# A change to a kernel

A Trainium2 kernel in raw Bass. Each change is traced through the code before it is run; then its result is given, and at the end why.

## The inputs

From the reference program:

~~~python
D_MODEL = 1024
BATCH = 1
SEQ = 128
DEPTH = 1
DEC_BATCH = 1
DEC_SEQ = 512
PAST_LEN = 128
F32 = jnp.float32
GRID_W = 64
D_MIX = 512
A_HEADS = 8
A_HD = 64
A_LORA_W = 64
A_LORA_A = 64
A_LORA_G = 128
B_HEADS = 8
B_HD = 64
WIN_R = 8
WIN_C = 16
C_GROUP = 16
C_GROUPS = D_MIX // C_GROUP
C_STATE = 64
N_EXPERTS = 64
TOP_K = 8
N_GROUPS = 8
TOPK_GROUPS = 4
D_EXPERT = 128
D_SHARED = 128
ROUTED_SCALE = 2.5
LN_EPS = 1e-5
GN_EPS = 64e-5
NEG = -1e30
Q_BLOCK = 128
DN_ALPHA = (2 * DEPTH) ** 0.25
DN_BETA = (8 * DEPTH) ** -0.25
A_COLS = 3 * D_MIX + 2 * A_LORA_W + 2 * A_LORA_A + A_LORA_G
IN_COLS = A_COLS + 3 * D_MIX + D_MIX + 3 * D_MODEL
kernel_name = 'hybrid_rwkv7_natten_s5_moe_diffusion_step'
~~~

## The kernel

This version passes the check below. Parts that the changes do not touch are left out, as marked.

~~~python
import itertools
from contextlib import ExitStack
import concourse.bass as bass
from concourse import mybir
from concourse.alu_op_type import AluOpType as ALU
F32 = mybir.dt.float32
F32R = mybir.dt.float32r
I32 = mybir.dt.int32
U32 = mybir.dt.uint32
ACT = mybir.ActivationFunctionType
AX = mybir.AxisListType
ds = bass.ds
P = 128
D = 1024
KT = D // P
TS, TP = 512, 128
N = TS + TP
NT = N // P
MIX = 512
MT = MIX // P
HEADS, HD = 8, 64
ACOLS = 3 * MIX + 2 * 64 + 2 * 64 + 128
RT = ACOLS // P
QCOL, KCOL, VCOL, UCOL, GCOL = ACOLS, ACOLS + MIX, ACOLS + 2 * MIX, ACOLS + 3 * MIX, ACOLS + 4 * MIX
# ... lines 25 to 62 left out
        eng.wait_ge(sem, v)
G_N, G_CH, G_ST = 32, 16, 64
GP = G_N // 2
CH = 8
NCS, NCP = TS // CH, TP // CH
NC = NCS + NCP
TWO_PI_HI, TWO_PI_LO = 6.28125, 0.0019353071795864769
ROUND = 12582912.0
R_T, K_T, V_T, LW_T, LA_T, LG_T = 0, MT, 2 * MT, 3 * MT, 3 * MT + 1, 3 * MT + 2
LEVELS = 7
U_R, U_KK, U_SIG, U_KD, U_BD = 0, 1, 2, 4, 6
# ... lines 74 to 81 stand in the diff
LATE_TAU = dict(zip(LATE_TAU, (range(e - n, e) for n, e in zip(LATE_TAU.values(), itertools.accumulate(LATE_TAU.values())))))
AT_TAU = {5: (0, 0), 6: (0, 1), 7: (0, 2), 8: (0, 3), 13: (1, 0), 14: (1, 1), 15: (1, 2), 16: (1, 3)}
NORM_TAU = {19: (0, 1), 20: (2, 3)}
LORA_TAU = {21: (0, 1, 2), 22: (3, 4, 5), 23: (6, 7, 8), 24: (9, 10, 11), 25: (12, 13), 26: (14, 15)}
KP_TAU = {RT + 1 + q: q for q in range(MT)}
VT_TAU = {21 + t: t for t in range(NT)}
ST_TAU = 17
def s5_powers(pw, sign, d):
    step = 1 if d == 0 else -1
    return [pw[:, c, ::step, sign, d].rearrange("p e j -> p j e").unsqueeze(3).to_broadcast([P, GP, CH, G_CH]) for c in range(2)]
def s5_cmul(eng, link, out_re, out_im, xr, xi, yr, yi, t, negate_im=False):
    eng.tensor_tensor(out_re, xr, yr, ALU.mult)
    link(eng.tensor_tensor(t, xi, yi, ALU.mult))
    yield
# ... lines 96 to 99 left out
    yield
    if negate_im:
        link(eng.scalar_tensor_tensor(out_im, out_im, -1.0, t, ALU.mult, ALU.subtract))
    else:
        link(eng.tensor_tensor(out_im, out_im, t, ALU.add))
    yield
def front_phase(nc, m, a):
    with ExitStack() as ctx:
        def sb(name, shape, dt=F32):
            return ctx.enter_context(nc.sbuf_tensor(name, shape, dt))
        def pb(name, shape):
# ... lines 111 to 117 stand in the diff
        nb, zs = sb("rw_nb", [P, 2, ZW - 2]), sb("rw_zs", [P, 2, ZW - 2])
        prow = nb[0:NPCOL, 0, 0:P]
        blk = sb("rw_blk", [P, P])
        tx, ty = sb("rw_tx", [P, P], I32), sb("rw_ty", [P, P], I32)
        mu2, ka1 = sb("rw_mu2", [P, 2, RT]), sb("rw_ka1", [P, MT])
        ps_s, ps_p = pb("ps_s", [P, 2, 512]), pb("ps_p", [P, 2, 512])
        ps_ad = pb("ps_ad", [P, 512])
        px = [pb(f"ps_x{i}", [P, 512]) for i in range(3)]
        s_in = sb("rw_sin", [HD, 2, HEADS, HD])
        s5c = ctx.enter_context(ExitStack())
        def s5b(name, shape):
            return s5c.enter_context(nc.sbuf_tensor(name, shape, F32))
        atd = s5b("s5_at", [P, 2, GP, CH, G_CH])
        vtd = s5b("s5_vt", [P, 2, GP, CH, G_CH])
        tmp_d, tmp_p = s5b("s5_tmpd", [P, GP, CH, G_CH]), s5b("s5_tmpp", [P, GP, CH, G_CH])
        pt = tmp_d[:].rearrange("p j t h -> p (j t h)")[:, 0:512].rearrange("p (a i c d j) -> p a i c d j", a=2, i=4, c=2, d=2)
        xs = s5b("s5_xs", [P, NT * D])
        x_sb = xs[:].rearrange("p (t d) -> p t d", t=NT)
        tt = xs[:, 0:G_N * P].rearrange("p (g q) -> p g q", g=G_N)
        at_more = s5b("s5_atx", [P, 2, 512])
        at_st = [xs[:, G_N * P + b * 512:G_N * P + (b + 1) * 512] for b in range(2)] + [at_more[:, b] for b in range(2)]
        rows = s5b("s5_rows", [P, P])
        crow = s5b("s5_crow", [P, 2, 2, P])
# ... lines 141 to 149 stand in the diff
        w2, a2 = sb("rw_w2", [P, MIX]), sb("rw_a2", [P, MIX])
        sg, bds = sb("rw_sg", [P, 4, N]), sb("rw_bd", [P, 2, N])
        vts = sb("rw_vt", [P, 2, MIX])
        lgs = sb("rw_lg", [P, N])
        vst = sb("zv_st", [P, 2, MIX])
        kp_sb = sb("kp_sb", [P, MIX])
        adr = zst[0:2, :, 0:512]
        cm, cmT = sb("ad_cm", [P, 64]), sb("ad_cmT", [64, P])
        sb("ad_under", [P, PART_UNDER])
        part = sb("ad_part", [P, 2, 2, 2 * P])
        pc, a8 = m.pc, m.a8
        (m.s_c, m.s_x, m.s_b0, m.s_b1, m.s_w0, m.s_w1, m.s_w2, m.s_w3, m.s_a0, m.s_a1, m.s_ident, m.s_pcol_mm, m.s_pcol,
         m.s_silu, m.s_ada, m.s_mod, m.s_xt_mm, m.s_ht, m.s_z_mm, m.s_z_act, m.s_z_dve, m.s_ad_mm, m.s_z_out0,
         m.s_z_out1, m.s_pad, m.s_mu, m.s_nb, m.s_zs, m.s_sh, m.s_kp_mm, m.s_kp, m.s_kp_out, m.s_v_mm, m.s_v_sb, m.s_v_out0,
         m.s_v_out1, m.s_nv_out, m.s_cm, m.s_cm_mm, m.s_cmT, m.s_cm_out, m.s_late, m.s_part, m.s_adr, m.s_adt, m.s_cc, m.s_cc_mm, m.s_ht2) = sems(
            nc, m, "s_c s_x s_b0 s_b1 s_w0 s_w1 s_w2 s_w3 s_a0 s_a1 s_ident s_pcol_mm s_pcol s_silu s_ada s_mod s_xt_mm s_ht "
            "s_z_mm s_z_act s_z_dve s_ad_mm s_z_out0 s_z_out1 s_pad s_mu s_nb s_zs s_sh s_kp_mm s_kp s_kp_out s_v_mm "
            "s_v_sb s_v_out0 s_v_out1 s_nv_out s_cm s_cm_mm s_cmT s_cm_out s_late s_part s_adr s_adt s_cc s_cc_mm s_ht2")
        (m.s_p5, m.s_p5c, m.s_d5, m.s_p5b, m.s_p5_mm, m.s_c5_mm, m.s_pc, m.s_csb, m.s_dt, m.s_sin, m.s_exps, m.s_dve5,
         m.s_pl5, m.s_bb, m.s_msk0, m.s_msk, m.s_vt, m.s_at, m.s_at_mm, m.s_at_sb, m.s_at_o0, m.s_at_o1, m.s_at_o2, m.s_at_o3, m.s_t_mm, m.s_tm,
         m.s_t_sb, m.s_vt_out, m.s_tt_out) = sems(
            nc, m, "s_p5 s_p5c s_d5 s_p5b s_p5_mm s_c5_mm s_pc s_csb s_dt s_sin s_exps s_dve5 s_pl5 s_bb s_msk0 s_msk s_vt "
            "s_at s_at_mm s_at_sb s_at_o0 s_at_o1 s_at_o2 s_at_o3 s_t_mm s_tm s_t_sb s_vt_out s_tt_out")
        (m.r_w, m.r_st, m.r_pool, m.r_blk, m.r_lev, m.r_st_mm, m.r_sm, m.r_act, m.r_kk, m.r_sq, m.r_n_mm, m.r_rt, m.r_dve,
         m.r_kkn, m.r_lora, m.r_mm, m.r_sg, m.r_bd, m.r_kd, m.r_v_mm, m.r_v_sb, m.r_v_o0, m.r_v_o1, m.r_o0, m.r_o1, m.r_o2,
         m.r_o3, m.r_bo0, m.r_bo1, m.r_spill, m.r_km) = sems(
            nc, m, "r_w r_st r_pool r_blk r_lev r_st_mm r_sm r_act r_kk r_sq r_n_mm r_rt r_dve r_kkn r_lora r_mm r_sg r_bd r_kd "
            "r_v_mm r_v_sb r_v_o0 r_v_o1 r_o0 r_o1 r_o2 r_o3 r_bo0 r_bo1 r_spill r_km")
        land_b, land_w, land_a = [m.s_b0, m.s_b1], [m.s_w0, m.s_w1, m.s_w2, m.s_w3], [m.s_a0, m.s_a1]
        z_out, v_out, at_out = [m.s_z_out0, m.s_z_out1], [m.s_v_out0, m.s_v_out1], [m.s_at_o0, m.s_at_o1, m.s_at_o2, m.s_at_o3]
        vt_out, sg_out, bd_out = [m.r_v_o0, m.r_v_o1], [m.r_o0, m.r_o1, m.r_o2, m.r_o3], [m.r_bo0, m.r_bo1]
        w_ada_t = a["w_ada"].rearrange("(k p) n -> p k n", p=P)
# ... lines 182 to 187 stand in the diff
            return kind, f, d
        def overlay_free(eng):
            eng.wait_ge(m.s_tt_out, 16)
            eng.wait_ge(m.s_vt_out, 64)
            for n in range(4):
                eng.wait_ge(at_out[n], 16 * 4)
        def last_z_out(tau):
            return 16 * ((tau - RT) // 2 + 1)
        def out_lora(sp, n):
            kind, f, d = lora(n)
            if kind == 0:
# ... lines 199 to 205 left out
        with nc.Block() as block:
            @block.sync
            def _(sp):
                def tile_in(i):
                    if i < NZ:
# ... lines 211 to 222 left out
                        sp.wait_ge(m.s_ada, j - 1)
                    sp.dma_start(w_ada[:, j % 2], w_ada_t[:, :, ts512(j)]).then_inc(land_b[j % 2], 16)
                    for t in ((), (0, 1), (2,), (3, 4))[j]:
                        x_in(t)
                for i in range(4):
                    tile_in(i)
                sp.dma_start(s_in[:], a["state_rwkv"].rearrange("d h v k -> v d h k")).then_inc(m.r_st, 16)
                for j in range(2):
                    ada_in(j)
                for tau in range(NZ):
                    for n in LORA_TAU.get(tau - 1, ()):
# ... lines 234 to 240 stand in the diff
                    if tau - 1 in AT_TAU:
                        d, j4 = AT_TAU[tau - 1]
                        for c in range(2):
                            n = 8 * d + 2 * j4 + c
                            sp.wait_ge(m.s_at_sb, n + 1)
                            sp.dma_start(m.at_dram[c, d, :, 512 * j4:512 * j4 + 512], at_st[n % 4]).then_inc(at_out[n % 4], 16)
                    if tau == 5 or tau == 13:
                        d = tau // 10
                        sp.wait_ge(m.s_vt, d + 1)
                        for c in range(2):
                            sp.dma_start(m.vt_dram[c, d], vtd[:, c].rearrange("p j t h -> p (j t h)")).then_inc(m.s_vt_out, 16)
# ... lines 252 to 260 left out
                    if tau == 18:
                        sp.wait_ge(m.s_sh, RT)
                        sp.dma_start(m.u_dram[U_R], zr[:, R_T:R_T + MT, 0:N]).then_inc(m.r_spill, 16)
                    if tau == 22:
                        sp.wait_ge(m.r_kkn, MT)
                        sp.dma_start(m.u_dram[U_KK], kk[:]).then_inc(m.r_spill, 16)
                        sp.wait_ge(m.r_lora, 2)
                        sp.dma_start(m.lg_dram, lgs[:]).then_inc(m.r_spill, 16)
                    if tau - 1 in VT_TAU:
                        t = VT_TAU[tau - 1]
                        sp.wait_ge(m.r_v_sb, t + 1)
                        sp.dma_start(m.vtok_dram[t], vts[:, t % 2]).then_inc(vt_out[t % 2], 16)
# ... lines 273 to 282 stand in the diff
                    for j in LATE_TAU.get(NZ + t, ()):
                        if j + 2 < ADA_LATE:
                            sp.wait_ge(m.s_late, j + 1)
                            ada_in(j + 2)
                    sp.wait_ge(m.s_v_sb, t + 1)
                    sp.dma_start(m.zv_dram[t], vst[:, t % 2]).then_inc(v_out[t % 2], 16)
                sp.dma_start(a["new_v"].rearrange("h t d -> t h d"),
                             vst[:, (NT - 1) % 2].rearrange("p (h d) -> p h d", h=HEADS)).then_inc(m.s_nv_out, 16)
                sp.wait_ge(m.s_kp, 1)
# ... lines 292 to 299 stand in the diff
                sp.wait_ge(vt_out[1], 16 * (NT // 2))
                for r in range(4):
                    sp.wait_ge(sg_out[r], 16 * 4)
                for r in range(2):
                    sp.wait_ge(bd_out[r], 16 * 4)
                sp.wait_ge(m.r_spill, 48)
                sp.wait_ge(m.s_nv_out, 16)
                sp.wait_ge(m.s_kp_out, 16)
                sp.wait_ge(m.s_cm_out, 16)
            @block.gpsimd
            def _(pool):
# ... lines 311 to 320 left out
                for c, name in enumerate(("s5_b_re", "s5_b_im")):
                    for e in range(2):
                        pool.dma_start(b_sb[e * G_ST:(e + 1) * G_ST, c],
                                       a[name].rearrange("(j e) p h -> e p j h", e=2)[e]).then_inc(m.s_p5b, 16)
                for c, name in enumerate(("s5_c_re", "s5_c_im")):
                    for j in range(GP):
                        pool.dma_start(crow[(j % 8) * G_CH:(j % 8 + 1) * G_CH, c, j // 8, :].rearrange("h (e p) -> h e p", e=2),
                                       a[name][2 * j:2 * j + 2].rearrange("e h p -> h e p")).then_inc(m.s_p5c, 16)
                G.memset(msk[:], 1.0).then_inc(m.s_msk0, 1)
                pool.wait_ge(m.s_msk0, 1)
                G.affine_select(out=msk[:, 0], in_=msk[:, 0], compare_op=ALU.is_ge, fill=0.0, base=15,
                                pattern=[[16, CH], [0, G_CH]], channel_multiplier=-1)
                G.affine_select(out=msk[:, 1], in_=msk[:, 1], compare_op=ALU.is_ge, fill=0.0, base=0,
                                pattern=[[-16, CH], [0, G_CH]], channel_multiplier=1).then_inc(m.s_msk, 1)
# ... lines 335 to 350 left out
                def table(d):
                    dn = s5_powers(pw, 1, d)
                    b = [bb[:, r, d].unsqueeze(2).to_broadcast([P, GP, CH, G_CH]) for r in range(2)]
# ... lines 354 to 356 left out
                for tau in range(1, RT + 1):
                    pool.wait_ge(m.s_z_act, tau)
                    pool.wait_ge(m.s_z_dve, tau)
# ... lines 360 to 375 left out
            def _(pe):
                mm, turn = nc.tensor.matmul, nc.tensor.transpose
                def z_tile(tau):
                    r, b = tau % 4, tau % 2
                    pe.wait_ge(land_w[r], 16 * (tau // 4 + 1))
                    if tau >= 2:
                        pe.wait_ge(m.s_z_act, tau - 1)
                        pe.wait_ge(m.s_z_dve, tau - 1)
                    for k in range(KT):
                        if tau == 0:
                            pe.wait_ge(m.s_ht, k + 1)
                        mm(ps_s[:, b, :], w_in[:, r, k, :], hT[:, k, 0:TS], start=(k == 0), stop=(k == KT - 1))
# ... lines 388 to 391 left out
                    for k in range(KT):
                        last = mm(ps_p[:, b, 0:TP], w_in[:, r, k, :], hT[:, k, TS:N], start=(k == 0), stop=(k == KT - 1))
# ... lines 394 to 487 left out
                for tau in range(NZ):
# ... lines 489 to 515 left out
                    if tau in KP_TAU:
                        q = KP_TAU[tau]
                        pe.wait_ge(m.s_z_dve, tau)
                        if q == 0:
                            pe.wait_ge(m.s_at_sb, 16)
                        turn(px[2][:, q * P:(q + 1) * P], zst[:, (tau - 1) % 2, TS:N], m.ident[:]).then_inc(m.s_kp_mm, 1)
# ... lines 522 to 531 left out
                for i in range(NZ, NZ + NV):
                    pe.wait_ge(land_w[i % 4], 16 * (i // 4 + 1))
                for t in range(NT):
                    if t < 2:
                        pe.wait_ge(m.s_z_act, NZ)
                    else:
                        pe.wait_ge(m.s_v_sb, t - 1)
                    for k in range(KT):
                        last = mm(ps_s[:, t % 2, :].rearrange("p (r c) -> p r c", r=4), hT[:, k, t * P:(t + 1) * P], w_in[:, :, k, :],
                                  start=(k == 0), stop=(k == KT - 1))
                    last.then_inc(m.s_v_mm, 1)
                    ada_late(NZ + t - 1)
# ... lines 544 to 547 left out
            def _(act):
# ... lines 549 to 566 left out
                act.wait_ge(m.s_sin, 1)
                A(w[:, 4], w[:, 0], ACT.Exp)
                A(w[:, 5], w[:, 0], ACT.Exp, scale=-1.0)
                A(w[:, 6], w[:, 2], ACT.Sin)
                A(w[:, 7], w[:, 3], ACT.Sin).then_inc(m.s_exps, 1)
                for j in range(2, 4):
                    ada_evict(j)
                act.wait_ge(m.s_mod, 1)
                for k in range(KT):
                    act.wait_ge(m.s_xt_mm, k + 1)
                    A(hT[:, k, 0:TS], px[k % 2][:], ACT.Identity, scale=m.modT[:, 1, k, 0:1],
# ... lines 578 to 584 stand in the diff
                    if tau == 0:
                        act.wait_ge(m.s_pad, 1)
                    A(z_parts(tau)[0], ps_s[:, tau % 2, :], ACT.Identity).then_inc(m.s_z_act, 1)
                def at_evict(n):
                    act.wait_ge(m.s_at_mm, n + 1)
                    if n >= 4:
                        act.wait_ge(at_out[n % 4], 16 * (n // 4))
                    if n == 0:
                        act.wait_ge(m.s_xt_mm, KT)
                    A(at_st[n % 4], px[2][:], ACT.Identity).then_inc(m.s_at_sb, 1)
                def squared(f):
# ... lines 596 to 614 left out
                for tau in range(NZ):
# ... lines 616 to 618 left out
                    if 1 <= tau <= RT:
                        act.wait_ge(m.s_z_act, tau)
                        act.wait_ge(m.s_z_dve, tau)
# ... lines 622 to 630 left out
                    if tau == ST_TAU:
                        act.wait_ge(m.s_sh, RT)
# ... lines 633 to 660 left out
            def _(dve):
# ... lines 662 to 668 left out
                V.tensor_scalar(mu2[:, 0], m.pcol[:, mu0:mu0 + RT], -1.0, 1.0, ALU.mult, ALU.add)
                V.tensor_scalar(mu2[:, 1], m.pcol[:, mu0:mu0 + RT], 0.5, None, ALU.mult)
# ... lines 671 to 707 left out
                V.tensor_copy(a8[:, 0, :, 0], pw[:, 0, CH - 1, 0])
                V.tensor_copy(a8[:, 0, :, 1], pw[:, 0, CH - 1, 0])
                V.tensor_scalar(a8[:, 1, :, 0], pw[:, 1, CH - 1, 0], -1.0, None, ALU.mult)
                V.tensor_copy(a8[:, 1, :, 1], pw[:, 1, CH - 1, 0])
# ... lines 712 to 725 left out
                for d in range(2):
                    g = [w[:, r, d].unsqueeze(2).to_broadcast([P, GP, G_CH]) for r in (10, 12)]
                    for _ in s5_cmul(V, link, bb[:, 0, d], bb[:, 1, d], b_sb[:, 0], b_sb[:, 1], g[0], g[1], tmp_d[:, :, 0]):
# ... lines 729 to 736 left out
                for k in range(KT):
                    dve.wait_ge(m.s_xt_mm, k + 1)
                    o = px[2][:, 0:P] if k % 2 == 0 else ps_p[:, 1, 0:P]
                    V.tensor_scalar(hT[:, k, TS:N], o, m.modT[:, 1, k, 1:2], m.modT[:, 0, k, 1:2], ALU.mult, ALU.add).then_inc(m.s_ht2, 1)
                for c0, c1 in ((0, ZS), (ZS + TS, ZP), (ZP + TP, ZW)):
                    last = V.memset(zr[:, 0:RT, c0:c1], 0.0)
                last.then_inc(m.s_pad, 1)
                def table(d):
                    up = s5_powers(pw, 0, d)
                    c = [c_sb[:, r].unsqueeze(2).to_broadcast([P, GP, CH, G_CH]) for r in range(2)]
                    yield from s5_cmul(V, link, vtd[:, 0], vtd[:, 1], c[0], c[1], up[0], up[1], tmp_d[:], True)
                first, second = table(0), table(1)
                dve.wait_ge(m.r_blk, 1)
                llink = Chain(dve, m.r_lev)
                llink(V.tensor_tensor(tx[:], tx[:], ty[:], ALU.bitwise_xor))
                def level(j):
                    llink(V.tensor_single_scalar(ty[:], tx[:], j, ALU.logical_shift_right))
                    llink(V.tensor_scalar(m.lev[:, 0, j], ty[:], 1.0, -1.0 if j == 0 else 1.0, ALU.is_equal, ALU.mult))
                    V.tensor_tensor(m.lev[:, 1, j], m.lev[:, 0, j], m.smask[:, 1], ALU.mult)
# ... lines 756 to 762 stand in the diff
                    V.tensor_copy(z_parts(tau)[1], ps_p[:, tau % 2, 0:TP]).then_inc(m.s_z_dve, 1)
                def shift(i):
                    t = ZA[i]
                    dve.wait_ge(m.s_nb, i + 1)
                    dve.wait_ge(m.s_zs, i + 1)
                    V.scalar_tensor_tensor(zr[:, t, 0:TS], nb[:, i % 2, 0:TS], mu2[:, 1, t:t + 1], zs[:, i % 2, 0:TS],
                                           ALU.mult, ALU.add)
                    V.scalar_tensor_tensor(zr[:, t, TS:N], nb[:, i % 2, ZP - 1:ZP - 1 + TP], mu2[:, 1, t:t + 1],
                                           zs[:, i % 2, ZP - 1:ZP - 1 + TP], ALU.mult, ALU.add).then_inc(m.s_sh, 1)
                def masked(d, j4):
                    i = 4 * d + j4
                    mk = msk[:, d].rearrange("p t h -> p (t h)").unsqueeze(1).to_broadcast([P, 4, P])
# ... lines 775 to 779 left out
                    for e in range(2):
# ... lines 781 to 784 left out
                        else:
                            dve.wait_ge(m.s_t_sb, 2 * i + e)
                            link(V.tensor_tensor(tm2[:], x, mk, ALU.mult))
                            V.tensor_tensor(o, o, tm2[:], ALU.add).then_inc(m.s_t_sb, 1)
# ... lines 789 to 827 left out
                for tau in range(NZ):
# ... lines 829 to 831 left out
                    if 2 <= tau < RT + 2:
# ... lines 833 to 837 left out
                    if 1 <= tau <= 4:
                        if tau == 1:
                            dve.wait_ge(m.s_c5_mm, 1)
                            V.tensor_copy(c_sb[:], px[2][:].rearrange("p (c j h) -> p c j h", c=2, h=G_CH)).then_inc(m.s_csb, 1)
# ... lines 842 to 863 left out
                for n in LORA_TAU[NZ - 1]:
                    keys(n)
                for t in range(NT):
                    sum_rows(NZ + t)
                dve.wait_ge(m.s_ad_mm, ADA_LATE // 2)
                V.tensor_tensor(cm[:].rearrange("p (j c) -> p j c", c=2), ps_ad[:, 32:96].rearrange("p (j c) -> p j c", c=2),
                                m.pcol[:, b0 + 16:b0 + 48].unsqueeze(2).to_broadcast([P, ADA_LATE, 2]), ALU.add).then_inc(m.s_cm, 1)
                dve.wait_ge(m.s_cm_mm, 1)
                V.tensor_copy(cmT[:], px[0][0:64, 0:P]).then_inc(m.s_cmT, 1)
        nc.all_engine_barrier()
def s5_scan(nc, m, a):
    NSL = 2 * NC
    with ExitStack() as ctx:
# ... lines 877 to 890 stand in the diff
        ps_u = pb("ps_5u", [P, 2, 4, P])
        ps_z = pb("ps_5z", [P, 4, 4, P])
        u_sb = sb("s5_u", [P, G_N, NC])
        ut = sb("s5_ut", [P, MT, P * CH])
        ps_g = pb("ps_5g", [P, 2, 512])
        zz = sb("s5_zz", [P, 2, GP, NSL])
        x = sb("s5_x", [P, 2, GP, NSL])
        xw = sb("s5_xw", [P, 3, 2, 2, GP])
        fin = sb("s5_fin", [P, 2, 2, GP])
        finT = zz[0:G_ST, 0, 0, 0:P]
# ... lines 901 to 915 stand in the diff
                for c in range(2):
                    for d in range(2):
                        sp.dma_start(vt[:, c, d].rearrange("p j t h -> p (j t h)"), m.vt_dram[c, d]).then_inc(m.s_lt, 16)
                for t in range(GT_S5):
                    sp.wait_ge(m.g5_mm, t + 1)
                    gate_weights(nc, m, a, sp, t + GATE_RING)
                    sp.wait_ge(m.g5_sg, t + 1)
                    sp.dma_start(m.g_dram[t], gs[:, t % 2]).then_inc(g5_out[t % 2], 16)
                for b in range(2):
# ... lines 925 to 931 stand in the diff
                    for q in range(4):
                        last = nc.tensor.transpose(ps_u[0:NC, n % 2, q, :], yc[:, n // 2, 4 * (n % 2) + q:N:CH], m.ident[:])
                    last.then_inc(m.s_ut_mm, 1)
                pe.wait_ge(m.s_ut_sb, 8)
                for n in range(8):
                    if n >= 2:
                        pe.wait_ge(m.s_u_sb, n - 1)
                    for q in range(4):
                        g = 4 * n + q
                        last = nc.tensor.transpose(ps_u[:, n % 2, q, 0:NC], ut[0:NC, g // 8, (g % 8) * P:(g % 8 + 1) * P],
# ... lines 942 to 950 stand in the diff
                        for e in range(2):
                            last = nc.tensor.matmul(ps_z[e * G_ST:(e + 1) * G_ST, n % 4, j, 0:NC],
                                                    atT[:, c, d, 4 * j4 + j, e * G_ST:(e + 1) * G_ST],
                                                    u_sb[:, 2 * (4 * j4 + j) + e, :], start=True, stop=True)
                    last.then_inc(m.s_zz_mm, 1)
                for t in range(GT_S5):
                    o = ps_gate[t % 2]
                    pe.wait_ge(m.g_land[t % GATE_RING], 16 * (t // GATE_RING + 1))
                    if t >= 2:
                        pe.wait_ge(m.g5_sg, t - 1)
                    for k in range(KT):
                        w = m.g_w[:, t % GATE_RING, k, :]
                        nc.tensor.matmul(o[:, 0, :], w, m.hT[:, k, 0:TS], start=(k == 0), stop=(k == KT - 1))
                        last = nc.tensor.matmul(o[:, 1, 0:TP], w, m.hT[:, k, TS:N], start=(k == 0), stop=(k == KT - 1))
                    last.then_inc(m.g5_mm, 1)
            @block.scalar
            def _(act):
                for n in range(8):
                    act.wait_ge(m.s_ut_mm, n + 1)
                    by_group = ut[0:NC, n // 2].rearrange("c (g s h) -> c s g h", g=8, s=CH)[:, 4 * (n % 2):4 * (n % 2) + 4]
                    nc.scalar.activation(by_group, ps_u[0:NC, n % 2].rearrange("c s (g h) -> c s g h", g=8),
                                         ACT.Identity).then_inc(m.s_ut_sb, 1)
                for n in range(8):
                    act.wait_ge(m.s_u_mm, n + 1)
                    nc.scalar.activation(u_sb[:, 4 * n:4 * n + 4, :], ps_u[:, n % 2, :, 0:NC], ACT.Identity).then_inc(m.s_u_sb, 1)
                for n in range(16):
                    c, d, j4 = n // 8, n // 4 % 2, n % 4
                    act.wait_ge(m.s_zz_mm, n + 1)
                    nc.scalar.activation(zz[:, c, 4 * j4:4 * j4 + 4, d * NC:(d + 1) * NC], ps_z[:, n % 4, :, 0:NC],
                                         ACT.Identity).then_inc(m.s_zz_sb, 1)
# ... lines 981 to 988 left out
            def _(dve):
# ... lines 990 to 993 left out
                V.memset(two(x, NCS, NSL - 1), 0.0).then_inc(m.s_x5, 1)
                dve.wait_ge(m.s_x5, 1)
                dve.wait_ge(m.s_zz_sb, 16)
                def step(n, s0, s1, o):
                    V.tensor_tensor(xw[:, 0], two(x, s0, s1), two(zz, s0, s1), ALU.add).then_inc(m.s_x5, 1)
                    dve.wait_ge(m.s_x5, n + 1)
                    V.tensor_tensor(xw[:, 1], xw[:, 0], a8[:, 0], ALU.mult)
                    V.tensor_tensor(xw[:, 2], xw[:, 0, :, ::-1], a8[:, 1], ALU.mult).then_inc(m.s_x5, 1)
                    dve.wait_ge(m.s_x5, n + 2)
                    V.tensor_tensor(o, xw[:, 1], xw[:, 2], ALU.add).then_inc(m.s_x5, 1)
                    dve.wait_ge(m.s_x5, n + 3)
# ... lines 1005 to 1012 left out
        flat = atT[:].rearrange("p c d j q -> p (c d j q)")
        y_f = flat[:, G_N * NC:G_N * NC + MT * N].rearrange("p (k n) -> p k n", k=MT)
        glu_w = flat[:, 5120:5120 + MT * MIX].rearrange("p (k n) -> p k n", k=MT)
        def by_token(j4, e):
            return ut[0:NC, j4].rearrange("c (t g h) -> c g t h", t=CH, g=8)[:, e:8:2]
        def y_out(j4, e):
            return ps_z[0:NC, 2 * (j4 % 2) + e].rearrange("c g (t h) -> c g t h", t=CH)
        with nc.Block() as block:
            @block.sync
            def _(sp):
                sp.dma_start(glu_w, a["s5_w_glu"].rearrange("(k p) n -> p k n", p=P)).then_inc(m.s_glu_w, 16)
                sp.wait_ge(m.s_yc5, MT)
                sp.dma_start(m.y_dram[2], yc[:]).then_inc(m.s_sp5, 16)
# ... lines 1026 to 1033 left out
            def _(pe):
                nc.tensor.transpose(ps_g[0:G_ST, 0, 0:P], fin[:].rearrange("p c d j -> p (c d j)"), m.ident[:]).then_inc(m.s_fin_mm, 1)
                pe.wait_ge(m.s_lt, 80)
                def outputs(j4):
                    if j4 >= 2:
                        pe.wait_ge(m.s_y5_sb, j4 - 1)
# ... lines 1040 to 1044 left out
                    for j in range(4):
                        for d in range(2):
                            for c in range(2):
                                for e in range(2):
                                    pr = slice(e * G_ST, (e + 1) * G_ST)
                                    last = nc.tensor.matmul(ps_z[0:NC, 2 * (j4 % 2) + e, j, :], x[pr, c, 4 * j4 + j, d * NC:(d + 1) * NC],
                                                            vt[pr, c, d, 4 * j4 + j].rearrange("p t h -> p (t h)"), start=False,
                                                            stop=(j == 3 and d == 1 and c == 1))
                                    if j == 3 and d == 1 and c == 1:
                                        last.then_inc(m.s_y5_mm, 1)
                def turned(f):
                    pe.wait_ge(m.s_y5_sb, f + 1)
                    pe.wait_ge(m.s_wt_sb, f + 1)
                    if f:
                        pe.wait_ge(m.s_f5_sb, 2 * f)
                    for t in range(CH):
                        last = nc.tensor.transpose(ps_u[:, t // 4, t % 4, 0:NC], ut[0:NC, f, t * P:(t + 1) * P],
                                                   m.ident[0:NC, 0:NC])
                    last.then_inc(m.s_f5_mm, 1)
# ... lines 1064 to 1069 left out
                pe.wait_ge(m.s_ge5, MT)
                pe.wait_ge(m.s_fin_sb, 1)
                for f in range(MT):
                    if f:
                        pe.wait_ge(m.s_glu_sb, f)
# ... lines 1075 to 1078 left out
                    last.then_inc(m.s_glu_mm, 1)
            @block.vector
            def _(dve):
# ... lines 1082 to 1084 left out
                def evict(j4):
                    dve.wait_ge(m.s_y5_mm, 2 * j4 + 2)
                    V.tensor_copy(by_token(j4, 0), y_out(j4, 0)).then_inc(m.s_y5_sb, 1)
                def features(f):
                    dve.wait_ge(m.s_f5_mm, f + 1)
                    for b in range(2):
                        o = y_f[:, f].rearrange("p (c t) -> p t c", t=CH)[:, 4 * b:4 * b + 4]
                        u = yc[:, f].rearrange("p (c t) -> p t c", t=CH)[:, 4 * b:4 * b + 4]
# ... lines 1093 to 1095 left out
                        V.tensor_tensor(o, o, ps_u[:, b, :, 0:NC], ALU.add).then_inc(m.s_f5_sb, 1)
# ... lines 1097 to 1101 left out
                for f in range(MT):
                    dve.wait_ge(m.s_glu_sb, f + 1)
                    V.tensor_tensor(yc[:, f], yc[:, f], y_f[:, f], ALU.mult).then_inc(m.s_yc5, 1)
            @block.scalar
            def _(act):
                def evict(j4):
                    act.wait_ge(m.s_y5_mm, 2 * j4 + 2)
                    nc.scalar.activation(by_token(j4, 1), y_out(j4, 1), ACT.Identity).then_inc(m.s_wt_sb, 1)
                def gelu(f):
                    act.wait_ge(m.s_f5_sb, 2 * f + 2)
                    nc.scalar.activation(y_f[:, f], y_f[:, f], ACT.Gelu_apprx_tanh).then_inc(m.s_ge5, 1)
# ... lines 1113 to 1120 left out
                for f in range(MT):
                    act.wait_ge(m.s_glu_mm, f + 1)
                    nc.scalar.activation(yc[:, f, 0:TS], ps_g[:, 0, :], ACT.Sigmoid, bias=m.pcol[:, b0 + f:b0 + f + 1])
                    nc.scalar.activation(yc[:, f, TS:N], ps_g[:, 1, 0:TP], ACT.Sigmoid,
                                         bias=m.pcol[:, b0 + f:b0 + f + 1]).then_inc(m.s_glu_sb, 1)
GT = 3 * D // P
GT_S5 = 8
GATE_RING = 3
def gate_weights(nc, m, a, eng, t):
    eng.dma_start(m.g_w[:, t % GATE_RING], a["w_in_t"][:, :, GCOL + t * P:GCOL + (t + 1) * P]).then_inc(m.g_land[t % GATE_RING], 16)
FILL_START = "GGGGAGGGGA"
FILL_GRAM, FILL_LAST, FILL_TURNED, FILL_MID, FILL_LEVEL = "GA", "G", "AG", "GA", "A"
FILL_RHS, FILL_SOLVE, FILL_STATE, FILL_NEXT = "G", "G", "GA", "GA"
def rwkv_phase(nc, m, a):
# ... lines 1135 to 1141 stand in the diff
        rwkv_finish(nc, m, a)
class Lane:
    def __init__(self, attn, gate):
        self.turn = {"A": attn, "G": gate}
    def __call__(self, pattern):
        for x in pattern:
            next(self.turn[x], None)
    def rest(self):
        self("AG" * (2 * NT))
def gate_lane(nc, m, a, ctx):
    hT, w, land, WR = m.hT, m.g_w, m.g_land, GATE_RING
# ... lines 1153 to 1176 left out
    def pe_lane(pe):
        for t in range(GT_S5, GT):
# ... lines 1179 to 1181 left out
            for ks in PIECES:
                for k in ks:
                    nc.tensor.matmul(ps_s[:], w[:, t % WR, k, :], hT[:, k, 0:TS], start=(k == 0), stop=(k == KT - 1))
                    last = nc.tensor.matmul(ps_p[:, 0:TP], w[:, t % WR, k, :], hT[:, k, TS:N], start=(k == 0), stop=(k == KT - 1))
# ... lines 1186 to 1200 left out
def attention_lane(nc, m, a, ctx):
# ... lines 1202 to 1204 left out
    def sb(name, shape):
        return ctx.enter_context(nc.sbuf_tensor(name, shape, F32))
    y_tok = sb("at_y", [P, NT, MIX])
# ... lines 1208 to 1216 left out
    turn_sb = [p_sb[:, 0:MIX].rearrange("p (q c) -> p q c", q=MT), pT[:, 0:MIX].rearrange("p (q c) -> p q c", q=MT)]
    ps_x, ps_y = (ctx.enter_context(nc.psum_tensor(x, [P, 512], F32)) for x in ("ps_ax", "ps_ay"))
    rpb_dram = nc.dram_tensor("rpb_dram", [HEADS * NDR, 127], F32)
# ... lines 1220 to 1229 left out
    def pair_in(eng, q):
# ... lines 1231 to 1233 left out
        eng.dma_start(zq[:, b], m.z_dram[q]).then_inc(land[b], 16)
        eng.dma_start(zk[:, b], m.z_dram[MT + q]).then_inc(land[b], 16)
# ... lines 1236 to 1409 left out
def rwkv_units(nc, m, a):
# ... lines 1411 to 1413 left out
    with ExitStack() as ctx:
        def sb(name, shape):
            return ctx.enter_context(nc.sbuf_tensor(name, shape, F32))
# ... lines 1417 to 1427 left out
        ktok, btok = sb("rc_ktok", [P, MIX]), sb("rc_btok", [P, MIX])
# ... lines 1429 to 1454 left out
        def vh(n, h):
            return m.vt[:, chunk(n), h * HD:(h + 1) * HD]
        with nc.Block() as block:
            @block.sync
            def _(sp):
# ... lines 1460 to 1470 left out
                sp.dma_start(m.vt[:], m.vtok_dram.rearrange("t p c -> p t c")).then_inc(m.c_vt, 16)
# ... lines 1472 to 1834 left out
def rwkv_finish(nc, m, a):
    with ExitStack() as ctx:
        def sb(name, shape):
            return ctx.enter_context(nc.sbuf_tensor(name, shape, F32))
        ya = sb("rf_ya", [P, MT, N])
        g2 = sb("rf_g2", [P, MIX])
        gg_ = sb("rf_gng", [P, MIX])
        gb = sb("rf_gnb", [P, MIX])
# ... lines 1843 to 1849 left out
        with nc.Block() as block:
# ... lines 1851 to 1880 left out
            def _(pool):
                for t in range(NT):
                    if t >= 2:
                        pool.wait_ge(m.f_y, t - 1)
                    nc.gpsimd.tensor_tensor(bv[:, t % 2], m.vt[:, t].rearrange("p (h v) -> p h v", h=HEADS),
# ... lines 1886 to 1912 left out
def merge_phase(nc, m, a):
# ... lines 1914 to 1918 left out
    with ExitStack() as c2:
# ... lines 1920 to 1926 left out
        w = h2_flat[:, 0:4 * MIX].rearrange("p (r k c) -> p r k c", r=4, k=MT)
        gs = h2_flat[:, 4 * MIX:4 * MIX + 4 * N].rearrange("p (r n) -> p r n", r=4)
# ... lines 1929 to 2042 left out
        def sb(name, shape, dt=F32):
            return ctx.enter_context(nc.sbuf_tensor(name, shape, dt))
# ... lines 2045 to 2055 left out
        before, ones = sb("ro_before", [P, P]), sb("ro_ones", [P, P])
# ... lines 2057 to 2334 left out
        def sb(name, shape, dt=F32):
            return ctx.enter_context(nc.sbuf_tensor(name, shape, dt))
# ... lines 2337 to 2501 left out
        def sb(name, shape, dt=F32):
            return ctx.enter_context(nc.sbuf_tensor(name, shape, dt))
# ... lines 2504 to 2581 left out
                    V.tensor_tensor(x, x, ps[:, t % 2], ALU.add).then_inc(m.e_sum, 1)
                    dve.wait_ge(m.e_sum, t + 1)
                    link(V.tensor_tensor(x, x, g2[:, c], ALU.mult))
                    link(V.scalar_tensor_tensor(x, m.x1[:, t], ALPHA, x, ALU.mult, ALU.add))
                    norm_stats(V, dve, link, m, x, st[:, t], mv[:, t], m.e_sqv, m.e_sq, t)
                    V.tensor_scalar(x, x, mv[:, t, 0:1], mv[:, t, 3:4], ALU.subtract, ALU.mult).then_inc(m.e_nrm, 1)
STOP_AFTER = None
def build(nc, a):
    m = Mem()
    a["w_in_t"] = a["w_in"].rearrange("(k p) n -> p k n", p=P)
    m.mods_dram = nc.dram_tensor("mods_dram", [2, 6 * D], F32).ap()
    m.h2_dram = nc.dram_tensor("h2_dram", [N, D], F32).ap()
# ... lines 2594 to 2600 stand in the diff
    m.vtok_dram = nc.dram_tensor("vtok_dram", [NT, P, MIX], F32).ap()
    m.lg_dram = nc.dram_tensor("lg_dram", [P, N], F32).ap()
    m.zv_dram = nc.dram_tensor("zv_dram", [NT, P, MIX], F32).ap()
    m.y_dram = nc.dram_tensor("y_dram", [3, P, MT, N], F32).ap()
    with ExitStack() as ctx:
        m.phase_sems = []
        def sb(stack, name, shape):
            return stack.enter_context(nc.sbuf_tensor(name, shape, F32))
        m.ident = sb(ctx, "ident", [P, P])
        m.pcol = sb(ctx, "pcol", [P, NPCOL])
        m.modT = sb(ctx, "modT", [P, 2, KT, 2])
        m.c_silu = sb(ctx, "c_silu", [P, KT, 2])
        with ExitStack() as mixer:
            m.pc = sb(mixer, "s5_pc", [P, 4, 2, GP])
            m.a8 = sb(mixer, "s5_a8", [P, 2, 2, 2, GP])
            m.lev = sb(mixer, "lev", [P, 2, LEVELS, P])
            m.smask, m.imask = sb(mixer, "smask", [P, 2, P]), sb(mixer, "imask", [P, 2, P])
# ... lines 2618 to 2623 stand in the diff
            m.g_land = [nc.alloc_semaphore(f"g_land{r}") for r in range(GATE_RING)]
            s5_scan(nc, m, a)
            clear_sems(nc, m)
            rwkv_phase(nc, m, a)
        with ExitStack() as tail:
            m.x1 = sb(tail, "x1", [P, NT, D])
            m.mT = sb(tail, "mT", [P, D // P, N])
            m.h2T = sb(tail, "h2T", [P, KT, N])
            m.acc = sb(tail, "acc", [P, NT, D])
            m.gj = sb(tail, "gj", [P, NT, TOPK])
            m.slot, m.gates = sb(tail, "ro_slot", [P, NT, E_N]), sb(tail, "ro_gates", [P, NT, E_N])
# ... lines 2635 to 2651 left out
_INS = {
# ... lines 2653 to 2655 left out
    "rwkv_mu": (ACOLS,), "rwkv_w0": (2, MIX), "rwkv_w2": (128, MIX), "rwkv_a0": (2, MIX), "rwkv_a2": (128, MIX),
    "rwkv_g2": (128, MIX), "rwkv_kk": (MIX,), "rwkv_ka": (MIX,), "rwkv_rk": (MIX,), "rwkv_gn_g": (MIX,),
    "rwkv_gn_b": (MIX,), "na_rpb": (HEADS * NDR, NDC), "s5_a_re": (2, 32, 64), "s5_a_im": (2, 32, 64),
    "s5_log_dt": (2, 32), "s5_b_re": (32, 64, 16), "s5_b_im": (32, 64, 16), "s5_c_re": (32, 16, 64),
    "s5_c_im": (32, 16, 64), "s5_d": (MIX,), "s5_w_glu": (MIX, MIX), "s5_b_glu": (MIX,), "w_branch": (3, MIX, D),
# ... lines 2661 to 2669 left out
def kernel(**inputs):
# ... lines 2671 to 2675 left out
    for name, shape in _INS.items():
        arrays["in_" + name] = np.ascontiguousarray(inputs[name]).reshape(shape)
        a[name] = nc.dram_tensor("in_" + name, shape, F32, kind="ExternalInput").ap()
    for name, shape in _OUTS.items():
        a[name] = nc.dram_tensor("out_" + name, shape, F32, kind="ExternalOutput").ap()
# ... lines 2681 to 2683 left out
~~~

## The check

Each version is built for the chip and then run in the instruction-level simulator with its race detector on. The run must end, and the outputs must be finite and agree with the reference within bounds. A version can fail by a data race, a semaphore race, a deadlock, NaN or inf, wrong values, a read of memory that it has not written, or a refusal by the build. The simulator fills memory that was never written with NaN and refuses most reads of bytes that still belong to an earlier tile.

## Change 1, to the kernel above

~~~diff
--- before.py
+++ after.py
@@ -74,8 +74,9 @@
 ZA = [K_T, K_T + 1, K_T + 2, K_T + 3, LW_T, LA_T, LG_T, V_T, V_T + 1, V_T + 2, V_T + 3, R_T, R_T + 1, R_T + 2, R_T + 3]
 ZCOLS = ([t * P for t in ZA] + [KCOL + q * P for q in range(MT)] + [QCOL + q * P for q in range(MT)]
          + [UCOL + q * P for q in range(MT)])
-ZSLOT = [MT + q for q in range(MT)] + [q for q in range(MT)] + [2 * MT + q for q in range(MT)]
+ZSLOT = [MT + q for q in range(MT)] + [q for q in range(MT)]
 NZ, NV = len(ZCOLS), MT
+NST = NZ - MT
 ADA_LATE = 4 * KT
 LATE_TAU = {6: 1, 7: 2, 8: 2, 13: 2, 14: 2, 15: 2, 16: 2, 18: 2, 21: 2, 22: 2, 23: 2, 24: 2, 26: 1, 27: 2, 28: 2, 29: 2, 30: 2}
 PART_UNDER = 5184
@@ -111,7 +112,7 @@
             return ctx.enter_context(nc.psum_tensor(name, shape, F32))
         zr = sb("zr", [P, RT, ZW])
         w_ada = zr[:].rearrange("p t c -> p (t c)")[:, 0:2 * KT * 512].rearrange("p (b k n) -> p b k n", b=2, k=KT)
-        hT = m.hT
+        hT, yc = m.hT, m.yc
         w_in = sb("w_in_sb", [P, 4, KT, P])
         ad = sb("w_ad_sb", [P, 2, KT // 2, 2 * P])
         zst = sb("z_st", [P, 2, N])
@@ -141,9 +142,12 @@
         dt_row, dt = s5b("s5_dt_row", [P, 2, GP, 2]), s5b("s5_dt", [P, 2, GP])
         w = s5b("s5_w", [P, 16, 2, GP])
         pw = s5b("s5_pw", [P, 2, CH, 2, 2, GP])
-        b_sb, bb = s5b("s5_b", [P, 2, GP, G_CH]), s5b("s5_bb", [P, 2, 2, GP, G_CH])
-        c_sb = s5b("s5_c", [P, 2, GP, G_CH])
-        msk, tm2 = s5b("s5_msk", [P, 2, CH, G_CH]), s5b("s5_tm2", [P, 4, P])
+        early = yc[:].rearrange("p k n -> p (k n)")
+        b_sb = early[:, 0:512].rearrange("p (c j h) -> p c j h", c=2, h=G_CH)
+        bb = early[:, 512:1536].rearrange("p (r d j h) -> p r d j h", r=2, d=2, h=G_CH)
+        c_sb = early[:, 1536:2048].rearrange("p (c j h) -> p c j h", c=2, h=G_CH)
+        tm2 = early[:, 2048:2560].rearrange("p (j q) -> p j q", j=4)
+        msk = s5b("s5_msk", [P, 2, CH, G_CH])
         s5c.close()
         kk = sb("rw_kk", [P, MT, N])
         sq, rn = sb("rw_sq", [P, 2, N]), sb("rw_rn", [P, 2, N])
@@ -182,6 +186,8 @@
         def z_parts(tau):
             if tau < RT:
                 return zr[:, ZA[tau], ZS:ZS + TS], zr[:, ZA[tau], ZP:ZP + TP]
+            if tau >= NST:
+                return yc[:, tau - NST, 0:TS], yc[:, tau - NST, TS:N]
             return zst[:, tau % 2, 0:TS], zst[:, tau % 2, TS:N]
         def lora(n):
             kind, f, d = n // 8, n // 2 % MT, n % 2
@@ -234,7 +240,7 @@
                         out_lora(sp, n)
                     sp.wait_ge(m.s_z_mm, tau + 1)
                     tile_in(tau + 4)
-                    if tau > RT:
+                    if RT < tau <= NST:
                         sp.wait_ge(m.s_z_act, tau)
                         sp.wait_ge(m.s_z_dve, tau)
                         sp.dma_start(m.z_dram[ZSLOT[tau - 1 - RT]], zst[:, (tau - 1) % 2]).then_inc(z_out[(tau - 1) % 2], 16)
@@ -273,10 +279,6 @@
                     for j in LATE_TAU.get(tau, ()):
                         sp.wait_ge(m.s_late, j + 1)
                         ada_in(j + 2)
-                tau = NZ
-                sp.wait_ge(m.s_z_act, tau)
-                sp.wait_ge(m.s_z_dve, tau)
-                sp.dma_start(m.z_dram[ZSLOT[tau - 1 - RT]], zst[:, (tau - 1) % 2]).then_inc(z_out[(tau - 1) % 2], 16)
                 for n in LORA_TAU[NZ - 1]:
                     out_lora(sp, n)
                 for t in range(NT):
@@ -292,8 +294,8 @@
                 sp.dma_start(a["new_k"].rearrange("h t d -> t h d"), kp_sb[:].rearrange("p (h d) -> p h d", h=HEADS)).then_inc(m.s_kp_out, 16)
                 sp.wait_ge(m.s_cmT, 1)
                 sp.dma_start(m.mods_dram.rearrange("c (j i) -> j c i", i=P)[2 * KT:6 * KT], cmT[:]).then_inc(m.s_cm_out, 16)
-                sp.wait_ge(z_out[0], 16 * (NZ - RT) // 2)
-                sp.wait_ge(z_out[1], 16 * (NZ - RT) // 2)
+                sp.wait_ge(z_out[0], 16 * (NST - RT) // 2)
+                sp.wait_ge(z_out[1], 16 * (NST - RT) // 2)
                 sp.wait_ge(v_out[0], 16 * ((NT + 1) // 2))
                 sp.wait_ge(v_out[1], 16 * (NT // 2))
                 sp.wait_ge(vt_out[0], 16 * ((NT + 1) // 2))
@@ -578,7 +580,7 @@
                       bias=m.modT[:, 0, k, 0:1]).then_inc(m.s_ht, 1)
                 def z_evict(tau):
                     act.wait_ge(m.s_z_mm, tau + 1)
-                    if tau >= RT + 2:
+                    if RT + 2 <= tau < NST:
                         act.wait_ge(z_out[tau % 2], last_z_out(tau - 2))
                         if RT <= tau - 2 < RT + MT:
                             act.wait_ge(m.s_kp_mm, tau - 2 - RT + 1)
@@ -756,7 +758,7 @@
                     llink(V.tensor_tensor(m.lev[:, 0, j], m.lev[:, 0, j], m.smask[:, 0], ALU.mult))
                 def z_evict(tau):
                     dve.wait_ge(m.s_z_mm, tau + 1)
-                    if tau >= RT + 2:
+                    if RT + 2 <= tau < NST:
                         dve.wait_ge(z_out[tau % 2], last_z_out(tau - 2))
                         if RT <= tau - 2 < RT + MT:
                             dve.wait_ge(m.s_kp_mm, tau - 2 - RT + 1)
@@ -877,14 +879,14 @@
         def sb(name, shape):
             return ctx.enter_context(nc.sbuf_tensor(name, shape, F32))
         pc, a8 = m.pc, m.a8
-        yc = sb("yc", [P, MT, N])
+        yc = m.yc
         atT = sb("s5_atT", [P, 2, 2, GP, P])
         tt_sb = sb("s5_ttl", [P, G_N, P])
         vt = sb("s5_vta", [P, 2, 2, GP, CH, G_CH])
-        (m.s_lu, m.s_la, m.s_lt, m.s_u_mm, m.s_u_sb, m.s_zz_mm, m.s_zz_sb, m.s_x5, m.s_y5_mm, m.s_y5_sb, m.s_f5_mm, m.s_f5_sb,
+        (m.s_la0, m.s_la1, m.s_la2, m.s_la3, m.s_lt, m.s_u_mm, m.s_u_sb, m.s_zz_mm, m.s_zz_sb, m.s_x5, m.s_y5_mm, m.s_y5_sb, m.s_f5_mm, m.s_f5_sb,
          m.s_ge5, m.s_glu_mm, m.s_glu_sb, m.s_glu_w, m.s_out5, m.s_fin_mm, m.s_fin_sb, m.s_du5, m.s_sp5, m.s_yc5, m.s_ut_mm,
          m.s_ut_sb, m.s_wt_sb) = sems(
-            nc, m, "s_lu s_la s_lt s_u_mm s_u_sb s_zz_mm s_zz_sb s_x5 s_y5_mm s_y5_sb s_f5_mm s_f5_sb s_ge5 s_glu_mm s_glu_sb "
+            nc, m, "s_la0 s_la1 s_la2 s_la3 s_lt s_u_mm s_u_sb s_zz_mm s_zz_sb s_x5 s_y5_mm s_y5_sb s_f5_mm s_f5_sb s_ge5 s_glu_mm s_glu_sb "
             "s_glu_w s_out5 s_fin_mm s_fin_sb s_du5 s_sp5 s_yc5 s_ut_mm s_ut_sb s_wt_sb")
         def pb(name, shape):
             return ctx.enter_context(nc.psum_tensor(name, shape, F32))
@@ -901,15 +903,14 @@
         gs = sb("s5_gs", [P, 2, N])
         (m.g5_mm, m.g5_sg, m.g5_o0, m.g5_o1) = sems(nc, m, "g5_mm g5_sg g5_o0 g5_o1")
         g5_out = [m.g5_o0, m.g5_o1]
+        at_land = [m.s_la0, m.s_la1, m.s_la2, m.s_la3]
         ps_gate = [ps_g, ps_u[:].rearrange("p b q c -> p b (q c)")]
         with nc.Block() as block:
             @block.sync
             def _(sp):
-                for q in range(MT):
-                    sp.dma_start(yc[:, q], m.z_dram[2 * MT + q]).then_inc(m.s_lu, 16)
                 for c in range(2):
                     for d in range(2):
-                        sp.dma_start(atT[:, c, d].rearrange("p j q -> p (j q)"), m.at_dram[c, d]).then_inc(m.s_la, 16)
+                        sp.dma_start(atT[:, c, d].rearrange("p j q -> p (j q)"), m.at_dram[c, d]).then_inc(at_land[2 * c + d], 16)
                 for t in range(GATE_RING):
                     gate_weights(nc, m, a, sp, t)
                 sp.dma_start(tt_sb[:].rearrange("p g q -> p (g q)"), m.tt_dram).then_inc(m.s_lt, 16)
@@ -925,7 +926,6 @@
                     sp.wait_ge(g5_out[b], 16 * (GT_S5 // 2))
             @block.tensor
             def _(pe):
-                pe.wait_ge(m.s_lu, 16 * MT)
                 for n in range(8):
                     if n >= 2:
                         pe.wait_ge(m.s_ut_sb, n - 1)
@@ -942,9 +942,10 @@
                                                    m.ident[0:NC, 0:NC])
                     last.then_inc(m.s_u_mm, 1)
                 pe.wait_ge(m.s_u_sb, 8)
-                pe.wait_ge(m.s_la, 64)
                 for n in range(16):
                     c, d, j4 = n // 8, n // 4 % 2, n % 4
+                    if j4 == 0:
+                        pe.wait_ge(at_land[2 * c + d], 16)
                     if n >= 4:
                         pe.wait_ge(m.s_zz_sb, n - 3)
                     for j in range(4):
@@ -1135,7 +1136,7 @@
     with ExitStack() as ctx:
         def sb(name, shape):
             return ctx.enter_context(nc.sbuf_tensor(name, shape, F32))
-        m.vt = sb("vt", [P, NT, MIX])
+        m.vt = m.yc[:].rearrange("p k n -> p (k n)").rearrange("p (t c) -> p t c", t=NT)
         m.yo = sb("yo", [P, NT, MIX])
         m.lg = sb("lg", [P, N])
         rwkv_units(nc, m, a)
@@ -2594,7 +2595,7 @@
     m.yj_dram = nc.dram_tensor("yj_dram", [N * TOPK, D], F32).ap()
     m.u_dram = nc.dram_tensor("u_dram", [8, P, MT, N], F32).ap()
     m.g_dram = nc.dram_tensor("g_dram", [GT, P, N], F32).ap()
-    m.z_dram = nc.dram_tensor("z_dram", [3 * MT, P, N], F32).ap()
+    m.z_dram = nc.dram_tensor("z_dram", [2 * MT, P, N], F32).ap()
     m.at_dram = nc.dram_tensor("at_dram", [2, 2, P, GP * P], F32).ap()
     m.vt_dram = nc.dram_tensor("vt_dram", [2, 2, P, GP * P], F32).ap()
     m.tt_dram = nc.dram_tensor("tt_dram", [P, G_N * P], F32).ap()
@@ -2618,6 +2619,7 @@
             m.st, m.rkh = sb(mixer, "st", [P, 2, MT, HD]), sb(mixer, "rkh", [P, MT, 2])
             m.bon, m.neghalf = sb(mixer, "bon", [P, NT, HEADS]), sb(mixer, "neghalf", [P, HEADS])
             m.hT = sb(mixer, "hT", [P, KT, N])
+            m.yc = sb(mixer, "yc", [P, MT, N])
             front_phase(nc, m, a)
             clear_sems(nc, m)
             m.g_w = sb(mixer, "gt_w", [P, GATE_RING, KT, P])
~~~

### Trace

1. The hunks, in order.
   - `ZSLOT` loses its four U entries, and `NST = NZ - MT` is new.
   - `front_phase` takes `yc = m.yc`.
   - `b_sb`, `bb`, `c_sb` and `tm2` become views of `yc`; `msk` stays an `s5b` tensor.
   - `z_parts` sends tau >= NST to `yc`.
   - SP's z store is limited to `RT < tau <= NST`, the store after the loop goes, and the final `z_out` waits change.
   - Both `z_evict` functions limit their `z_out`/`s_kp_mm` waits to tau < NST.
   - In `s5_scan`, `yc = m.yc`, the `s_lu` loads and wait go, and `s_la` is split into four semaphores.
   - `m.vt` becomes a view of `m.yc`, `z_dram` shrinks to `2 * MT`, and `m.yc` is allocated in `mixer`.

2. Constants. ACOLS = 1536 + 128 + 128 + 128 = 1920, so RT = 15, NZ = 15 + 12 = 27 and NST = 23. Tau 15..18 are K, 19..22 are Q and 23..26 are U. `ZSLOT` has 8 entries, indexed by `tau - 1 - RT` for tau 16..23, which is 0..7. `z_dram` has 8 slots. The printed attention reads use `q` and `MT + q`, 0..7. No index leaves its range.

3. The views. `yc` holds 4 * 640 = 2560 floats per partition. `b_sb` takes 0..511 as 2*16*16. `bb` takes 512..1535 as 2*2*16*16. `c_sb` takes 1536..2047 and `tm2` takes 2048..2559 as 4*128. They are disjoint and end exactly at 2560. Inferred axes are j = 16 for the first three and q = 128 for `tm2`, so later indexing such as `bb[:, r, d]` and `c_sb[:, r]` keeps its shape. Each stays contiguous, full-partition SBUF of F32, legal for Pool, VectorE and DMA.

4. Space and overlay. Does the fixed `PART_UNDER` still place `part` safely? The second set before `part` sums to 2560 + 1280 + 1280 + 512 + 512 + 2560 + 1280 + 1024 + 640 + 1024 + 512 + 64 + 128 + 5184 = 18560, so `part` is 18560..19583. In the s5 set, `atd` through `rows` end at 18560, `crow` at 19072, `dt_row` and `dt` at 19168, `w` at 19680 and `pw` at 20704. Nothing before `b_sb` moved, so `part` covers the same `crow`/`dt`/`w` bytes. `msk` now starts at 20704, above `part`. The s5 set falls from 23520 to 20960 floats, and `m.yc` adds 2560: the front peak is unchanged. In `s5_scan` and `rwkv_phase`, `yc` and `vt` were local tensors of 2560 floats each, so those totals are unchanged too.

5. The old `b_sb`..`tm2` bytes lay above `part`, so nothing overwrote them later. Now U evictions do. Tau 23 writes 0..639, tau 24 writes 640..1279, tau 25 writes 1280..1919 and tau 26 writes 1920..2559, with ScalarE on the first 512 of each and VectorE on the last 128. Can a reader be late?
   - `bb` is read by Pool in `table(d)`. SP at tau 17 waits `s_at_sb` for n = 14, 15, up to 16, and the PE transposes feeding these read Pool's finished `atd`. SP issues the weights of tile 23 by `tile_in(tau + 4)` at tau 19, after that. PE's `z_tile(23)` waits `land_w`, and both evictions wait `s_z_mm` 24. Pool's last read therefore precedes the first overwrite.
   - `b_sb` is read by VectorE to make `bb`, which precedes the Pool tables.
   - `c_sb` is read by VectorE's two tables into `vtd`. SP waits `s_vt` 2 at tau 13, before it issues tile 23. Closed by the same chain.

6. `tm2` is written and read by VectorE in `masked`. ScalarE overwrites 2048..2431 at tau 26 and VectorE overwrites 2432..2559. ScalarE waits `s_z_mm` 27; PE's `z_tile(26)` waits `s_z_dve` 25, so VectorE has finished `z_evict(24)`. Are all eight `masked` calls ahead of it? The calls themselves are left out. `tt` is floats 12288..16383, and `kp_sb` is 12672..13183, overlaying it; `vst`, `vts` and `sg` overlay `vtd`/`tmp_d`/`xs` as well. `overlay_free` waits `s_tt_out` 16, the store of the finished `tt`. VectorE's norm work at tau 19 and 20 uses overlaid buffers such as `rn`. The `tt` results, hence `tm2`, are finished ahead of those uses, well before tau 24. The printed lines give no sign of a later `masked`. VectorE against itself is closed by the same chain: its `z_evict(26)` waits `s_z_mm` 27 too, behind PE's wait for `s_z_dve` 25, and the last `tm2` read is many instructions before that count.

7. Is any s5 view read before its write because it moved? `b_sb` is filled by the four Pool DMAs on `s_p5b`, `c_sb` by the copy at tau 1 with `s_csb`, `bb` by the chained `s5_cmul`, and `tm2` by the tensor_tensor before its add. No other writer touches `m.yc` before tau 23.

8. Store counts. SP stores tau-1 = 15..22, four per parity, 64 each; the final waits ask `16 * (23 - 15) // 2` = 64. Both are met. At tau 17 the eviction waits `last_z_out(15)` = 16. At tau 22 it waits `last_z_out(20)` = 48, and slot 0 has had 16, 18 and 20, so 48. At tau 23 no `zst` is written, so no wait is owed. The `s_kp_mm` condition concerns tau 17..20, all below 23, so none of it is lost.

9. Removed SP waits. At tau 24..26 and after the loop SP waited `s_z_act` and `s_z_dve`. PE still guards its banks: `z_tile` waits tau - 1 on both, and the V part waits `s_z_act` NZ before reusing `ps_s`. The remaining SP actions have their own waits. `s_z_dve` 27 loses its SP wait; is it safe against `clear_sems`? VectorE later copies `cmT`, and SP waits `s_cmT` 1. The Trainium skill on PSUM says that VectorE's queue is strict FIFO. `nc.all_engine_barrier()` then stands before the clear. Fewer waits cannot make a new cycle here.

10. PE in `s5_scan` reads `yc[:, n // 2, 4 * (n % 2) + q:N:CH]` with no wait. The writers are ScalarE and VectorE in the front. ScalarE's count 27 was waited on by PE (`s_z_act`, NZ). VectorE's last eviction precedes `cmT` and then the all-engine barrier. Is a barrier an ordering for engine data? The second s5 block opens with a transpose of `fin`, written in the first block, with no semaphore in between, so a block end orders compute writes. The new path has no DMA write, whose landing a barrier might miss. Closed.

11. Values. Formerly `zst` held TS then TP columns, stored to `z_dram[8 + q]` and loaded to `yc[:, q]`. Now `yc[:, tau - 23, 0:TS]` and `[TS:N]` hold the same columns for q = 0..3. All 2560 floats are written. `ZS` padding does not enter.

12. `at_land`. The tuple and the string both begin s_la0..s_la3, s_lt, s_u_mm and continue alike. DMA (c, d) increments `at_land[2c + d]` by 16. PE waits at n = 0, 4, 8, 12 for indices 0, 1, 2, 3, and n maps to (c, d) = (0,0), (0,1), (1,0), (1,1). One DMA per semaphore makes 16 unambiguous. `s_lt` stays 16 + 64 = 80. All four have landed before block two overlays `atT` with `y_f` and `glu_w`.

13. `m.vt`: 5 * 512 = 2560 floats over `m.yc`. Its load is in `rwkv_units`. Earlier uses of `yc` in `s5_scan` are the store `m.y_dram[2]` with `s_sp5` and compute. The wait after that store is left out, but `vt` formerly began right after `g_w`, exactly where `yc` had been, so the hazard is unchanged: now yc and vt both sit before `g_w`. `m.yc` lives in `mixer`, past `rwkv_finish`. Indexing such as `m.vt[:, chunk(n), ...]` works on a view.

14. No fault remains. The riskiest access is the U eviction at tau 23..26 over `bb` and `tm2`. It is closed for `bb` by `sp.wait_ge(m.s_at_sb, n + 1)` ahead of `tile_in`, and for `tm2` by the `s_tt_out` wait of `overlay_free`, whose call sites are not printed. Forecast: the run ends with unchanged values.

Verdict before the run: it passes the check (chance of passing: 88 in 100).

### Result

The version passed the check. It also gave the right result on a Trainium2 chip.

## Why change 1 passed

A near version read memory that it had not written, or went out of bounds:

~~~text
RuntimeError: Attempt to read data for sbuf tensor yc (id: 77) accessed memory that's potentially conflicting with
  - yc_in (line 111, 
~~~

From that version to this one (the hunks that bear on the fault; 2 others are left out):

~~~diff
--- before.py
+++ after.py
@@ -81,5 +81,4 @@
 LATE_TAU = {6: 1, 7: 2, 8: 2, 13: 2, 14: 2, 15: 2, 16: 2, 18: 2, 21: 2, 22: 2, 23: 2, 24: 2, 26: 1, 27: 2, 28: 2, 29: 2, 30: 2}
 PART_UNDER = 5184
-YC_UNDER = 1288
 LATE_TAU = dict(zip(LATE_TAU, (range(e - n, e) for n, e in zip(LATE_TAU.values(), itertools.accumulate(LATE_TAU.values())))))
 AT_TAU = {5: (0, 0), 6: (0, 1), 7: (0, 2), 8: (0, 3), 13: (1, 0), 14: (1, 1), 15: (1, 2), 16: (1, 3)}
@@ -114,5 +113,5 @@
         zr = sb("zr", [P, RT, ZW])
         w_ada = zr[:].rearrange("p t c -> p (t c)")[:, 0:2 * KT * 512].rearrange("p (b k n) -> p b k n", b=2, k=KT)
-        hT = m.hT
+        hT, yc = m.hT, m.yc
         w_in = sb("w_in_sb", [P, 4, KT, P])
         ad = sb("w_ad_sb", [P, 2, KT // 2, 2 * P])
@@ -160,6 +162,4 @@
         sb("ad_under", [P, PART_UNDER])
         part = sb("ad_part", [P, 2, 2, 2 * P])
-        sb("yc_under", [P, YC_UNDER])
-        yc = sb("yc_in", [P, MT, N])
         pc, a8 = m.pc, m.a8
         (m.s_c, m.s_x, m.s_b0, m.s_b1, m.s_w0, m.s_w1, m.s_w2, m.s_w3, m.s_a0, m.s_a1, m.s_ident, m.s_pcol_mm, m.s_pcol,
@@ -880,4 +880,5 @@
             return ctx.enter_context(nc.sbuf_tensor(name, shape, F32))
         pc, a8 = m.pc, m.a8
+        yc = m.yc
         atT = sb("s5_atT", [P, 2, 2, GP, P])
         tt_sb = sb("s5_ttl", [P, G_N, P])
@@ -901,5 +902,4 @@
         finT = zz[0:G_ST, 0, 0, 0:P]
         gs = sb("s5_gs", [P, 2, N])
-        yc = sb("yc", [P, MT, N])
         (m.g5_mm, m.g5_sg, m.g5_o0, m.g5_o1) = sems(nc, m, "g5_mm g5_sg g5_o0 g5_o1")
         g5_out = [m.g5_o0, m.g5_o1]
@@ -2620,4 +2620,5 @@
             m.bon, m.neghalf = sb(mixer, "bon", [P, NT, HEADS]), sb(mixer, "neghalf", [P, HEADS])
             m.hT = sb(mixer, "hT", [P, KT, N])
+            m.yc = sb(mixer, "yc", [P, MT, N])
             front_phase(nc, m, a)
             clear_sems(nc, m)
~~~

The U tiles no longer pass through `z_dram`. The front phase evicts them into `yc`, and `s5_scan` transposes that buffer with no load in between. The handover could most easily break on who owns those bytes.

One tensor holds it together. `m.yc = sb(mixer, "yc", [P, MT, N])` is allocated in `mixer`, and both phases take that handle (`hT, yc = m.hT, m.yc` and `yc = m.yc`). `z_parts` and the PE transposes therefore name the same live tensor, and all 4 * 640 columns are written.

The near version wrote `yc_in`, placed by `YC_UNDER`, and allocated a second `yc` after `gs` in `s5_scan`. Its message says that a read of `yc` met bytes "potentially conflicting with" `yc_in`. The message names no instruction. The deciding rule comes from the check and this message: the simulator refuses most reads, under one tensor, of bytes that were written under another that overlaps it. That the padding was meant to match the two addresses is inferred from `YC_UNDER`.

With the longer-lived tensor, `b_sb`, `bb`, `c_sb` and `tm2` moved into it and `m.vt` became a view of it. By the printed shapes the s5 set now takes 20960 floats and `m.yc` 2560, together the 23520 that the s5 set took before, so the front peak is unchanged.

The trace in hindsight. Steps 10 and 11 carried the forecast: the U evictions fill all of `yc` before the PE transposes it. Step 10 asked only about order. No step asked whether writer and reader use one tensor, which the near version's failure shows to be the sharp risk; step 14 named the reuse of `bb` and `tm2` instead.

Step 6 rests on left-out lines: the `masked` calls and the call sites of `overlay_free`. Step 10 infers that a block end orders compute writes from the `fin` transpose, whose writer is left out. Step 13 does not see the wait after the `y_dram` store and argues instead from the old placement of `vt` and `yc` that the hazard is unchanged. The pass settles the `tm2` and barrier doubts for the simulator. The chip run gave the right result, but one result does not prove those orders.

To carry over. When a change hands SBUF data from one phase to the next without a copy, check that writer and reader use the same allocated tensor, alive across both phases, and not two tensors padded to one address; then check that every early view of it is dead before the handed-over data is written.
